# A change to a kernel

A Trainium2 kernel in raw Bass. Each change is traced through the code before it is run; then its result is given, and at the end why.

## The inputs

From the reference program:

~~~python
D_MODEL = 1024
BATCH = 1
SEQ = 256
DEPTH = 1
CHUNK = 128
N_SGU_GROUPS = 8
SGU_WIDTH = D_MODEL
SGU_GROUP_DIM = SGU_WIDTH // N_SGU_GROUPS
N_HEADS = 8
HEAD_DIM = 128
ATTN_WIDTH = N_HEADS * HEAD_DIM
Q_BLOCK = 128
D_FF = -(-8 * D_MODEL // (3 * 256)) * 256
EPS = 1e-6
_IN_SIZES = (SGU_WIDTH, SGU_WIDTH, ATTN_WIDTH, ATTN_WIDTH, ATTN_WIDTH, D_MODEL, D_MODEL, N_HEADS)
IN_WIDTH = sum(_IN_SIZES)
IN_SPLITS = tuple(int(s) for s in np.cumsum(_IN_SIZES)[:-1])
GRID_W = 64
N_MEM = 256
HEAD_DIM_2 = 64
MIX_WIDTH = D_MODEL
POOL_WIDTH = MIX_WIDTH // 4
POOL_WINDOWS = (2, 4, 8, 16)
POOL_GROUP = POOL_WIDTH // len(POOL_WINDOWS)
MLSTM_WIDTH = MIX_WIDTH // 4
MLSTM_HEADS = MLSTM_WIDTH // HEAD_DIM_2
MLSTM_CHUNK = 128
MLSTM_CONV = 5
ATTN_Q_WIDTH = MIX_WIDTH // 2
ATTN_Q_HEADS = ATTN_Q_WIDTH // HEAD_DIM_2
ATTN_KV_HEADS = ATTN_Q_HEADS // 4
ATTN_KV_WIDTH = ATTN_KV_HEADS * HEAD_DIM_2
ROPE_THETA = 10000.0
IN_COLS = sum(IN_SPLITS_2)
CA_HEADS = 4
N_EXPERTS = 16
def setup_inputs(seed=0):
    out = dict(first_inputs(seed))
    for name, value in second_inputs(seed + 1).items():
        if name != "x":
            out[name + "_2"] = value
    return out
def setup_inputs(seed=0):
    import zlib
    import numpy as np
    out = dict(_drawn_inputs(seed))
    spreads = {}
    factors = {'norm_mix_g_2': 2.904,
     'pool_scale_2': 4.181,
     'mlstm_norm_g_2': 6.765,
     'q_norm_g_2': 8.0,
     'k_norm_g_2': 8.0,
     'norm_mem_g_2': 8.0,
     'norm_ffn_g_2': 3.372}
    for name, (base, spread) in spreads.items():
        noise = np.random.default_rng([zlib.crc32(name.encode()), seed]).standard_normal(out[name].shape)
        drawn = base * np.exp(spread * noise) if base else spread * noise
        out[name] = jnp.asarray(drawn.astype(out[name].dtype))
    for name, factor in factors.items():
        out[name] = (out[name] * factor).astype(out[name].dtype)
    return out
~~~

## The kernel

This version passes the check below. Parts that the changes do not touch are left out, as marked.

~~~python
from contextlib import ExitStack
import concourse.bass as bass
from concourse import mybir
F32 = mybir.dt.float32
F32R = mybir.dt.float32r
U8 = mybir.dt.uint8
U32 = mybir.dt.uint32
ACT = mybir.ActivationFunctionType
ALU = mybir.AluOpType
AX = mybir.AxisListType
P = 128
T = 256
D = 1024
KD = 8
UNIT = 2048
NSPLIT = 5
NRAW = 3
# ... lines 18 to 26 left out
POOL_PIECES = ()
GAINED = 24
GROWN = 2.0 ** 64
# ... lines 30 to 36 stand in the diff
    def up(self, *names):
        self.count += 1
        for name in names:
            self.value[name] = self.count
        return self.sem, 1
    def at(self, *names):
        return self.sem, max(self.value.get(name, 0) for name in names)
    def so_far(self):
        return self.sem, self.count
# ... lines 46 to 52 left out
def piece_low(lo, lop, p):
    on_pool = sum(q <= p for q in POOL_PIECES)
    return (lop.sem, on_pool) if p in POOL_PIECES else (lo.sem, p + 1 - on_pool)
# ... lines 56 to 59 left out
def build(nc, ctx, io, out):
    def place(name, shape, dt, at):
        with ExitStack() as below:
            if at:
                below.enter_context(nc.sbuf_tensor(name + "_at", [P, at], U8))
            return below.enter_context(nc.sbuf_tensor(name, shape, dt))
    def sem(name):
        return ctx.enter_context(nc.semaphore(name))
    def at(kb):
        return int((kb - 0.5) * 1024)
    def low(kb):
        return int(kb * 1024)
    X = place("X", [P, 2, D], F32, 0)
    CON = place("CON", [P, NCON], F32, low(8))
# ... lines 74 to 90 left out
    RAW = [place(f"RAW{i}", [P, UNIT], F32, at(95 + 8 * i)) for i in range(NRAW)]
    XN = place("XN", [P, 2, D], F32, at(119))
    G = [place(f"G{i}", [P, D], F32, at(127 + 4 * i)) for i in range(2)]
    XR = place("XR", [P, 4, 2, 2, P], F32, at(143))
# ... lines 95 to 120 left out
    CV = place("CV", [P, 2, 512], F32, at(203))
# ... lines 122 to 151 left out
    TAP = [place(f"TAP{i}", [P, T], F32, at(kb)) for i, kb in enumerate((193, 194, 131, 132))]
    MS = place("MS", [P, T], F32, at(195))
    NAC = place("NAC", [P, 2, P], F32, at(196))
    SP_ = [place(f"SP{i}", [P, 512], F32, at(kb)) for i, kb in enumerate((151.5, 153.5, 175.5, 127))]
    ST_ = [place(f"ST{i}", [P, 512], F32, at(119 + 2 * i)) for i in range(4)]
    CQ = place("CQ", [P, 4, T], F32, at(195))
    XJ = place("XJ", [P, 512], F32, at(193))
    QR = place("QR", [P, 4, T], F32, at(27))
# ... lines 160 to 166 stand in the diff
    CL = place("CL", [P, T], F32R, at(198))
    CR = place("CR", [P, T], F32R, at(199))
    HT = place("HT", [P, KD, T], F32, at(15))
    RWG = place("RWG", [P, KD, 32], F32, low(8.5))
    LP = [place(f"LP{i}", [P, P], F32, low(9.5 + i / 2)) for i in range(2)]
# ... lines 172 to 181 left out
    SEL0 = place("SEL0", [P, 2, 32], F32, at(16))
# ... lines 183 to 199 left out
    PB = [ctx.enter_context(nc.psum_tensor(f"PB{i}", [P, 512], F32)) for i in range(8)]
    ident = CON[:, 0:128]
# ... lines 202 to 207 left out
    COUNT = CON[:, 1024:1056]
# ... lines 209 to 211 left out
    def small(n=1):
        c = [next(cols) for _ in range(n)]
        return SM[:, c[0]:c[0] + n]
    prod, turn, mixd, moe = (Signal(sem(n)) for n in ("s_product", "s_turned", "s_mixed", "s_expert"))
    hi, act = Signal(sem("s_high")), Signal(sem("s_activated"))
# ... lines 217 to 228 stand in the diff
    s_second = {i: sem(f"s_second{i}") for i in (0, 1, 2, 3, 4, 6, 8, 12, 16, 20)}
    s_third = [sem("s_third0"), sem("s_third1")]
    s_ring = [sem(f"s_ring{j}") for j in range(3)]
    s_half = [sem(f"s_half{i}") for i in range(10)]
    s_end = [sem(f"s_end{i}") for i in range(5)]
    halves = [slice(0, 512), slice(512, 1024)]
    tiles = [slice(0, P), slice(P, T)]
    wfv = WFR[:, 0:T].rearrange("p (k c) -> p k c", k=KD)
    gwv = [w[:, :].rearrange("p (k c) -> p k c", k=KD) for w in (GWH, GWL)]
    def row(name, n):
        return io[name].rearrange("(a n) -> a n", a=1).to_broadcast([P, n])
    def column(name):
        return io[name].rearrange("(n a) -> n a", a=1)
# ... lines 242 to 260 left out
    rn = {n: small() for n in ss}
# ... lines 262 to 271 left out
    rank, ss_last = small(2), small()
# ... lines 273 to 294 left out
    def tensor(e):
# ... lines 296 to 326 left out
        def rtile(u, bank, tile, input_at, name, ah=XTH, al=XTL, between=None):
# ... lines 328 to 337 left out
        def turn_tile(src, tile, banks, waits, frees, name):
            for j in range(2):
                e.wait_ge(*waits[j])
                if frees:
                    e.wait_ge(*frees[j])
                for k in range(4 * j, 4 * j + 4):
# ... lines 344 to 350 stand in the diff
            for t in range(2):
                e.wait_ge(*gps.at(("r", f"x{t}")))
                r = e.matmul(PB[6][:, tiles[t]], rn[f"x{t}"].to_broadcast([P, P]), ident, start=True, stop=True)
# ... lines 354 to 379 left out
        def fox_turn(h):
# ... lines 381 to 385 left out
            i.then_inc(*turn.up(("fox", h)))
# ... lines 387 to 523 left out
        def turn_qk(t):
# ... lines 525 to 528 left out
            i.then_inc(*turn.up(("qk", t)))
# ... lines 530 to 534 left out
        for t in range(2):
# ... lines 536 to 538 left out
            if t == 0:
# ... lines 540 to 543 left out
                i.then_inc(*turn.up("gates"))
# ... lines 545 to 570 left out
        def attn_turn(i):
            e.wait_ge(*(gps if i in (1, 2) else vec).at(("attn_p", i)))
            for j in range(2):
# ... lines 574 to 577 left out
                w.then_inc(*turn.up(("attn", i, j)))
# ... lines 579 to 585 left out
        def scan_scores(h):
            r, qb, kb = half(h), h // 2, 2 + h // 2
            e.wait_ge(*vec.at(("qk", qb), ("qk", kb), *([("scan_w", h - 1, 1)] if h else [])))
# ... lines 589 to 661 left out
        for b in range(2):
            for t in range(2):
                i = e.transpose(PB[b][:, tiles[t]], HS[:, t, b * P:(b + 1) * P], ident)
            i.then_inc(*turn.up(("hs", b)))
# ... lines 666 to 671 left out
        QB, TB, SB = (4, 6), (5, 7), ((0, 1), (2, 3))
        def ca_turn_query(t):
# ... lines 674 to 677 left out
            i.then_inc(*turn.up(("ca_q", t)))
        def ca_scores(t):
            e.wait_ge(*act.at(("ca_qt", t)))
            for j in range(2):
                e.wait_ge(*vec.at(("xq", t, j)))
                for h in (2 * j, 2 * j + 1):
                    i = e.matmul(PB[SB[t][j]][:, (h % 2) * T:(h % 2) * T + T], CQ[:, h, tiles[t]], CK[:, h, :], start=True, stop=True)
                i.then_inc(*mixd.up(("ca_s", t, j)))
        def ca_turn(t):
            for j in range(2):
                for h in (2 * j, 2 * j + 1):
                    e.wait_ge(*vec.at(("ca_p", t, h)))
                    for s in range(2):
                        x = (h % 2) * T + s * P
                        i = e.transpose(PB[SB[t][j]][:, x:x + P], CP[:, 2 * h + s, tiles[t]], ident)
                i.then_inc(*turn.up(("ca_p", t, j)))
        def ca_values(t):
# ... lines 695 to 701 stand in the diff
                if k % 4 == 0:
                    e.wait_ge(*vec.at(("xq", t, k // 4)))
                i = rk(U_CQ + k // 4, k % 4, k, QB[t], XQH, XQL, t, k == 0, k == 7)
# ... lines 705 to 708 left out
        def ca_out(t, n, ks):
            u = U_CO + n
            for k in ks:
                if n == k == 0:
                    e.wait_ge(*vec.at(("ca_o", t)))
                i = rk(u, k, k, SB[t][n], OTH, OTL, t, k == 0, k == 3)
# ... lines 715 to 736 left out
        def keep_busy(b, n):
            for _ in range(n):
                e.matmul(PB[b][:, 0:P], ident, ident, start=True, stop=True)
        def router_parts(t):
            for k in range(KD):
                if k == 0:
                    e.wait_ge(*(vec.at(("ht", t))))
                elif k == 4:
                    e.wait_ge(*(act.at(("ht", t))))
                c = k % 4
# ... lines 747 to 753 stand in the diff
            hv, lv = unit_at(u, 4)
            for k in range(4):
                i = mm3(PB[3 - 3 * n][:, 0:T], OTH[:, k, P:T], OTL[:, k, P:T], hv[:, k, c], lv[:, k, c], k == 0, k == 3)
            i.then_inc(*prod.up(("ca_out", 1, 1 + n), *([("unit", u)] if n else [])))
        def turn_last(part, blocks):
            e.wait_ge(*vec.at(("res", 1, part)))
            for k in blocks:
                i = e.transpose(PB[6 + k // 4][:, (k % 4) * P:(k % 4 + 1) * P], X[:, 1, k * P:(k + 1) * P], ident)
            i.then_inc(*turn.up(("route", 1, part)))
        ca_out(1, 0, range(4))
# ... lines 764 to 784 stand in the diff
            else:
                e.wait_ge(*gps.at(("places", q)))
# ... lines 787 to 795 left out
        def gather_first(k):
            b = 3 + 3 * (k % 2)
# ... lines 798 to 803 stand in the diff
            e.wait_ge(*(vec.at(("y", x - 2, 2)) if x > 1 else vec.at("cols")))
            for k in range(KD):
                for t in range(2):
                    i = e.matmul(PB[3][:, 32 * k:32 * k + 32], X[:, t, k * P:(k + 1) * P], SEL[:, t, 32 * x:32 * x + 32], start=t == 0, stop=t == 1)
# ... lines 808 to 823 left out
        def expert_hidden(x):
            if x == 15:
# ... lines 826 to 832 stand in the diff
        def expert_out(x, m, between=None):
            b = 3 - m % 2
# ... lines 835 to 852 left out
        def combine(x, m):
            g, c = GT[x % 2], slice(T * (m % 2), T * (m % 2) + T)
            late = x == 15 and m >= 2
            banks = [t if late and m == 3 else 4 + 2 * t + m // 2 for t in range(2)]
            for t, b in enumerate(banks):
                if x == 0 and m % 2 == 0:
                    e.wait_ge(*(vec.at(("index", 0)) if b == 4 else vec.at(("sel", 2)) if b == 5 else act.at(("xs", 0, 7)) if b == 6 else vec.at(("sel", 3))))
                    e.matmul(PB[b][:, :], ident, X[:, t, T * m:T * m + 512], start=True, stop=False)
            e.wait_ge(*vec.at(("y", x, m), ("gt", x)))
            for t, b in enumerate(banks):
                stop = late or (x, m) in ((14, 3), (15, 1))
                e.matmul(PB[b][:, c], g[:, tiles[t]], YL[m % 2][:, :], start=False, stop=False)
                e.matmul(PB[b][:, c], g[:, tiles[t]], YH[m % 2][:, :], start=False, stop=stop).then_inc(*moe.up(("comb", x, m, t)))
        def begin_late(m):
            c = slice(T * (m % 2), T * (m % 2) + T)
# ... lines 868 to 874 stand in the diff
            if k + 2 < KD:
                gather_first(k + 2)
# ... lines 877 to 879 left out
        for j in range(2):
            i = e.matmul(PB[3][:, 16 * j:16 * j + 16], REP[:, j, :, :].rearrange("p q c -> p (q c)"), ident[0:16, 0:16], start=True, stop=True)
        i.then_inc(*moe.up("cols"))
        gather(1)
        for x in range(16):
            if x:
                expert_in(x, 0)
                combine(x - 1, 3)
                for k in range(1, KD):
# ... lines 889 to 891 left out
                    if x == 15:
                        if k == 5:
                            e.wait_ge(*gps.at("ones"))
                            e.wait_ge(s_gf, 16)
                            for i in range(2):
                                e.matmul(PB[2 + i][:, :], ONES[:, :], FROW[:, halves[i]], start=True, stop=True).then_inc(*moe.up(("gf", i)))
                        if 2 <= k < KD - 1:
                            if k == 5:
                                e.wait_ge(*act.at(("gf", 0)))
# ... lines 901 to 908 left out
        for m in range(3):
            expert_out(15, m)
            if m < 2:
                keep_busy(2 + m, 5)
# ... lines 913 to 915 left out
                keep_busy(2 + m, 5)
        expert_out(15, 3, lambda: combine(15, 2))
        combine(15, 3)
    def scalar(e):
        done = [0]
        def high(n):
            for _ in range(n):
                p = done[0]
# ... lines 924 to 930 stand in the diff
                elif q == 0:
                    e.wait_ge(*raw_in(u))
                    if u >= NSPLIT:
                        e.wait_ge(*prod.at(("unit", u - NSPLIT)))
                if p == 4 * U_CQ:
                    e.wait_ge(s_gmem, 16)
                src, h, _ = piece_at(p)
                for c, g in with_gain(p):
                    i = e.activation(h[:, c], src[:, c], ACT.Copy, scale=g)
                if not with_gain(p):
                    i = e.activation(h, src, ACT.Copy)
                i.then_inc(*hi.up())
        def squares_in(t, h, name, at_):
            e.wait_ge(*at_)
            e.activation(XN[:, t, halves[h]], X[:, t, halves[h]], ACT.Square, scale=1.0 / 32, accum_out=ss[name][h]).then_inc(*act.up((name, h)))
        def high_turned(t, j, bank, dst, at_, name):
            e.wait_ge(*at_)
            ps = PB[bank][:, :].rearrange("p (k c) -> p k c", k=4)
            e.activation(dst[:, 4 * j:4 * j + 4, tiles[t]], ps, ACT.Copy).then_inc(*act.up((name, t, j)))
# ... lines 950 to 958 left out
        def values_out(half_, t):
# ... lines 960 to 962 left out
            e.activation(VA[:, t, halves[half_]], PB[bank][:, :], ACT.Copy, scale=rn[f"x{t}"]).then_inc(*act.up(("va", half_, t)))
        e.dma_start(GCOL[:, :], io["mix_pre_g"]).then_inc(s_gcol, 16)
        e.wait_ge(*gps.at("mh"))
        e.activation(first_act, MH[:, 0:1], ACT.Square).then_inc(*act.up())
        def high_block(k):
            e.activation(XRH[:, k, :].rearrange("p (t c) -> p t c", t=2), XR[:, k // 2, :, k % 2, :], ACT.Copy).then_inc(*act.up(("xr", k)))
        def high_pair(pr):
            e.activation(XRH[:, 2 * pr:2 * pr + 2, :].rearrange("p k (t c) -> p k t c", t=2), XR[:, pr, :, :, :].rearrange("p t k c -> p k t c"),
                         ACT.Copy).then_inc(*act.up(("xr", 2 * pr), ("xr", 2 * pr + 1)))
# ... lines 972 to 984 stand in the diff
        high(3)
        e.dma_start(CON[:, 0:128], io["con"][:, 0:128]).then_inc(s_id, 16)
        high(4)
        e.dma_start(WFR[:, :], io["wf"]).then_inc(s_wf, 16)
# ... lines 989 to 996 left out
        for pr in range(4):
            e.wait_ge(*vec.at(("n_in", pr)))
            e.activation(XTH[:, 2 * pr:2 * pr + 2, :].rearrange("p k (t c) -> p k t c", t=2),
                         XR[:, pr, :, :, :].rearrange("p t k c -> p k t c"), ACT.Copy).then_inc(*act.up(("xt_in", pr)))
        for t in range(2):
            values_out(1, t)
        def constants_in(b):
            if b == 0:
                e.dma_start(CON[:, 128:NCON], io["con"][:, 128:NCON]).then_inc(s_rest, 16)
                e.dma_start(SGC[:, :], io["sgc"]).then_inc(s_c, 16)
            elif b == 1:
                e.dma_start(WT[:, :, :], io["wsp"]).then_inc(s_c, 16)
                e.dma_start(BSP[:, :, :], io["bsp"].rearrange("(a g t) -> a g t", a=1, g=8).to_broadcast([P, 8, P])).then_inc(s_c, 16)
            elif b == 2:
                e.dma_start(RW[:, :, :], io["rw"]).then_inc(s_c, 16)
                e.dma_start(RG[:, :], io["rg"]).then_inc(s_c, 16)
            elif b == 3:
                e.dma_start(PIOTA[:, :], io["piota"]).then_inc(s_c, 16)
        def joined(dst, bank, name, scale=1.0):
# ... lines 1016 to 1032 left out
        def fox_turn(h):
            e.wait_ge(*turn.at(("fox", h)))
# ... lines 1035 to 1037 left out
        def fox_scores(h):
            i = h % 2
            nm, rs, _ = fox_small[h]
            e.wait_ge(*vec.at(("fox_s", h, 0)))
            if h > 1:
                e.wait_ge(*turn.at(("fox", h - 2)))
# ... lines 1044 to 1071 left out
        e.dma_start(MEM[:, :, :], io["mem"]).then_inc(s_mem, 16)
# ... lines 1073 to 1078 left out
        for t in range(2):
            nmu, ms, _ = vn_small[t]
# ... lines 1081 to 1126 left out
        e.dma_start(GWR[:, :], io["wgates"]).then_inc(s_gw, 16)
# ... lines 1128 to 1168 left out
        e.dma_start(CW[:, :, :], io["cw"]).then_inc(s_c2, 16)
        e.dma_start(PSC[:, :], io["psc"]).then_inc(s_c2, 16)
        e.dma_start(PWB[:, :, :], io["pwb"]).then_inc(s_c2, 16)
        e.wait_ge(*turn.at(("mix", 1, 1)))
        e.dma_start(AG[:, :, :, :], io["ag"]).then_inc(s_c2, 16)
# ... lines 1174 to 1199 left out
        def turn_qk(t):
            e.wait_ge(*turn.at(("qk", t)))
            e.activation(QKT[:, 0:4, tiles[t]], PB[2][:, :].rearrange("p (c x) -> p c x", c=4), ACT.Copy)
            e.activation(QKT[:, 4, tiles[t]], PB[3][:, 0:P], ACT.Copy).then_inc(*act.up(f"qkt{t}"))
# ... lines 1204 to 1240 left out
        def attn_scores(i):
            nm, rs = at_small[i]
            e.wait_ge(*vec.at(("attn_m", i)))
            if i > 1:
                e.wait_ge(*turn.at(("attn", i - 2, 1)))
# ... lines 1246 to 1255 left out
        def attn_turn(i):
            for j in range(2):
                e.wait_ge(*turn.at(("attn", i, j)))
# ... lines 1259 to 1261 left out
        def memory_values(q):
            c, t = divmod(q, 2)
            e.wait_ge(*prod.at(("cv", q)))
            e.activation(CV[:, t, T * c:T * c + T], PB[6][:, 0:T], ACT.Copy).then_inc(*act.up(("cv", q)))
        memory_values(0)
        for pr, bank in ((0, 1), (1, 0)):
# ... lines 1268 to 1284 left out
        e.dma_start(GMEM[:, :], io["norm_mem_g_2"]).then_inc(s_gmem, 16)
# ... lines 1286 to 1298 left out
        e.dma_start(COUNT, io["iota"][:, 0:32]).then_inc(s_iota, 16)
# ... lines 1300 to 1312 left out
        def cross_squares(t):
            for h in range(2):
# ... lines 1315 to 1317 left out
                e.activation(XJ[:, :], X[:, t, halves[h]], ACT.Square, scale=1.0 / 32, accum_out=ss[f"me{t}"][h]).then_inc(*act.up((f"me{t}", h)))
# ... lines 1319 to 1324 left out
        QB, TB, SB = (4, 6), (5, 7), ((0, 1), (2, 3))
        def ca_query(t):
            e.wait_ge(*prod.at(("ca_q", t)))
            e.wait_ge(*gps.at(("r", f"me{t}")))
            e.activation(QR[:, :, tiles[t]], PB[QB[t]][:, :].rearrange("p (h c) -> p h c", h=4), ACT.Copy, scale=rn[f"me{t}"]).then_inc(*act.up(("ca_q", t)))
        def ca_turn_query(t):
            e.wait_ge(*turn.at(("ca_q", t)))
            e.activation(CQ[:, :, tiles[t]], PB[TB[t]][:, :].rearrange("p (h c) -> p h c", h=4), ACT.Copy).then_inc(*act.up(("ca_qt", t)))
        def ca_scores(t):
            nm, rs = ca_small[t]
            for j in range(2):
                e.wait_ge(*vec.at(("ca_m", t, j)))
                for h in (2 * j, 2 * j + 1):
                    e.activation(CP[:, 2 * h:2 * h + 2, tiles[t]], PB[SB[t][j]][:, (h % 2) * T:(h % 2) * T + T].rearrange("p (s c) -> p s c", s=2),
                                 ACT.Exp, scale=SC, bias=nm[:, h:h + 1], accum_out=rs[:, h:h + 1]).then_inc(*act.up(("ca_e", t, h)))
# ... lines 1340 to 1346 stand in the diff
        ca_query(0)
        high(2)
# ... lines 1349 to 1358 left out
        def squares(t, h):
            e.wait_ge(*vec.at(("res", t, max(h, 1 - t))))
            if t or h:
# ... lines 1362 to 1385 stand in the diff
            e.wait_ge(*moe.at(("first", k)))
            e.activation(XS[0][:, k, :], PB[3 + 3 * (k % 2)][:, 0:32], ACT.Copy, scale=RG[:, k:k + 1]).then_inc(*act.up(("xs", 0, k)))
        def expert_hidden(x):
            e.wait_ge(*moe.at(("chunk", x, 15)))
            if x:
                e.wait_ge(*turn.at(("sg", x - 1)))
            e.activation(SG[:, :], PB[0][:, :], ACT.Silu).then_inc(*act.up(("sg", x)))
            e.wait_ge(*turn.at(("sg", x)))
# ... lines 1394 to 1405 left out
        for k in range(KD):
            gather_first(k)
            if k == 4:
                e.wait_ge(*vec.at(("places", 3)))
                e.dma_start(IOTA[:, :], io["iota"]).then_inc(s_iota, 16)
        for x in range(16):
            if x == 14:
                e.wait_ge(*vec.at(("xs", 15)))
                e.dma_start(FROW[:, :], io["final_norm_g_2"].rearrange("(a n) -> a n", a=1)).then_inc(s_gf, 16)
            if x == 15:
                e.wait_ge(*moe.at(("chunk", 15, 11)))
                for i in range(2):
                    e.wait_ge(*moe.at(("gf", i)))
                    e.activation(GF[:, halves[i]], PB[2 + i][:, :], ACT.Copy).then_inc(*act.up(("gf", i)))
# ... lines 1420 to 1422 left out
        def part_squares(t, m, at_, before):
# ... lines 1424 to 1426 left out
            e.activation(SG[:, c], PB[4 + 2 * t + m // 2][:, c], ACT.Square, scale=1.0 / 32, accum_out=MS3[:, t, m - 1:m]).then_inc(*act.up(("part", t, m)))
# ... lines 1428 to 1434 left out
        e.wait_ge(*act.at(("part", 1, 2)))
        e.activation(SG[:, 0:T], PB[0][:, T:2 * T], ACT.Square, scale=1.0 / 32, accum_out=MS3[:, 0, 2:3]).then_inc(*act.up(("part", 0, 3)))
# ... lines 1437 to 1440 left out
    def vector(e):
        done = [0]
        def low(n):
            for _ in range(n):
                p = done[0]
                done[0] += 1
                if p not in POOL_PIECES:
                    src, h, l = piece_at(p)
                    e.wait_ge(hi.sem, p + 1)
                    if p == 4 * U_CQ:
                        e.wait_ge(s_gmem, 16)
                    for c, g in with_gain(p):
                        i = e.scalar_tensor_tensor(out=l[:, c], in0=src[:, c], scalar=g, in1=h[:, c].bitcast(F32), op0=ALU.mult, op1=ALU.subtract)
                    if not with_gain(p):
                        i = e.tensor_tensor(l, src, h.bitcast(F32), ALU.subtract)
                    i.then_inc(*lo.up())
        def low_turned(t, j, bank, h, l, name):
            ps = PB[bank][:, :].rearrange("p (k c) -> p k c", k=4)
            e.wait_ge(*act.at((name, t, j)))
            e.tensor_tensor(l[:, 4 * j:4 * j + 4, tiles[t]], ps, h[:, 4 * j:4 * j + 4, tiles[t]].bitcast(F32), ALU.subtract).then_inc(*vec.up((name, t, j)))
# ... lines 1461 to 1465 left out
        def prenorm(t, name, g, gain_value, out_name):
# ... lines 1467 to 1470 left out
            for h in range(2):
                c = halves[h]
                e.scalar_tensor_tensor(out=XN[:, t, c], in0=X[:, t, c], scalar=rn[name], in1=G[g][:, c], op0=ALU.mult, op1=ALU.mult).then_inc(*vec.up((out_name, t, h)))
        def postnorm(t, name, g, gain_value, out_name):
# ... lines 1475 to 1481 left out
            for h in range(2):
                c = halves[h]
                e.scalar_tensor_tensor(out=X[:, t, c], in0=XN[:, t, c], scalar=rn[name], in1=X[:, t, c], op0=ALU.mult, op1=ALU.add).then_inc(*vec.up((out_name, t, h)))
        def low_block(k):
            e.wait_ge(*act.at(("xr", k)))
            e.tensor_tensor(XRL[:, k, :].rearrange("p (t c) -> p t c", t=2), XR[:, k // 2, :, k % 2, :],
                            XRH[:, k, :].rearrange("p (t c) -> p t c", t=2).bitcast(F32), ALU.subtract).then_inc(*vec.up(("xr", k)))
        def low_pair(pr):
            e.wait_ge(*act.at(("xr", 2 * pr)))
            e.tensor_tensor(XRL[:, 2 * pr:2 * pr + 2, :].rearrange("p k (t c) -> p k t c", t=2), XR[:, pr, :, :, :].rearrange("p t k c -> p k t c"),
                            XRH[:, 2 * pr:2 * pr + 2, :].rearrange("p k (t c) -> p k t c", t=2).bitcast(F32),
# ... lines 1493 to 1503 stand in the diff
        low(7)
        for t in range(2):
# ... lines 1506 to 1509 left out
        for pr in range(4):
            scaled_rows = XR[:, pr, :, :, :].rearrange("p t k c -> p k t c")
# ... lines 1512 to 1514 left out
        for pr in range(4):
            e.wait_ge(*act.at(("xt_in", pr)))
            e.tensor_tensor(XTL[:, 2 * pr:2 * pr + 2, :].rearrange("p k (t c) -> p k t c", t=2), XR[:, pr, :, :, :].rearrange("p t k c -> p k t c"),
                            XTH[:, 2 * pr:2 * pr + 2, :].rearrange("p k (t c) -> p k t c", t=2).bitcast(F32),
                            ALU.subtract).then_inc(*vec.up(*([("xt_in", pr // 2)] if pr % 2 else [])))
        def joined(dst, bank, name, scale=1.0):
# ... lines 1521 to 1651 left out
            e.tensor_tensor(g[:, :], g[:, :], PB[b0][:, 0:T], ALU.add).then_inc(*vec.up(("up", f, 0)))
            e.wait_ge(*act.at(("up", f, 1)))
            e.tensor_tensor(v[:, :], v[:, :], PB[b0 + 1][:, 0:T], ALU.add).then_inc(*vec.up(("up", f, 1)))
# ... lines 1655 to 1682 left out
        def rotary_squares(t):
            ms, _ = rot_small[t]
            e.wait_ge(*act.at(("rt", t)))
            e.tensor_reduce(ms, rt, AX.X, ALU.add).then_inc(*vec.up())
            e.wait_ge(*vec.so_far())
            e.tensor_scalar(ms, ms, 1.0 / 64, EPS, op0=ALU.mult, op1=ALU.add).then_inc(*vec.up(("rot_ms", t)))
        def rotary(t):
            _, r = rot_small[t]
# ... lines 1691 to 1729 left out
        e.wait_ge(*turn.at("gates"))
# ... lines 1731 to 1749 left out
        def attn_scores(i):
            nm, _ = at_small[i]
            e.wait_ge(*mixd.at(("attn_s", i)))
            for j in range(2):
                e.tensor_reduce(nm[:, 2 * j:2 * j + 2], PB[2 + 2 * (i % 2) + j][:, :].rearrange("p (t s) -> p t s", t=2), AX.X, ALU.max).then_inc(*vec.up())
            e.wait_ge(*vec.so_far())
            e.tensor_scalar(nm, nm, -0.125, None, op0=ALU.mult).then_inc(*vec.up(("attn_m", i)))
        def attn_norm(i):
            _, rs = at_small[i]
# ... lines 1759 to 1843 left out
        e.tensor_reduce(ms, HQ[:, :, :].rearrange("p t (h c) -> p (t h) c", c=64), AX.X, ALU.add).then_inc(*vec.up())
# ... lines 1845 to 1855 left out
        def add_tile(t, bank, kind, name, ns=range(2)):
            for n in ns:
                e.wait_ge(*prod.at((kind, t, n)))
                e.tensor_tensor(X[:, t, halves[n]], X[:, t, halves[n]], PB[bank + n][:, :], ALU.add).then_inc(*vec.up((name, t, n)))
# ... lines 1860 to 1870 left out
        QB, SB = (4, 6), ((0, 1), (2, 3))
        def ca_scores(t):
            nm, rs = ca_small[t]
            for j in range(2):
                c = nm[:, 2 * j:2 * j + 2]
                e.wait_ge(*mixd.at(("ca_s", t, j)))
                e.tensor_reduce(c, PB[SB[t][j]][:, :].rearrange("p (h s) -> p h s", h=2), AX.X, ALU.max).then_inc(*vec.up())
                e.wait_ge(*vec.so_far())
                e.tensor_scalar(c, c, -SC, None, op0=ALU.mult).then_inc(*vec.up(("ca_m", t, j)))
            for j in range(2):
# ... lines 1881 to 1884 left out
                for h in (2 * j, 2 * j + 1):
                    a = CP[:, 2 * h:2 * h + 2, tiles[t]]
                    e.tensor_scalar(a, a, rs[:, h:h + 1], None, op0=ALU.mult).then_inc(*vec.up(("ca_p", t, h)))
        def ca_values(t):
            e.wait_ge(*act.at(("ca_o", t)))
            e.tensor_tensor(OTL[:, :, tiles[t]], PB[QB[t]][:, :].rearrange("p (h c) -> p h c", h=4), OTH[:, :, tiles[t]].bitcast(F32), ALU.subtract).then_inc(*vec.up(("ca_o", t)))
# ... lines 1891 to 1896 left out
        def router_turned(t):
            e.wait_ge(*turn.at(("route", t, 0)))
            e.tensor_copy(HT[:, 0:4, tiles[t]], PB[4 + 2 * t][:, :].rearrange("p (k c) -> p k c", k=4)).then_inc(*vec.up(("ht", t)))
# ... lines 1900 to 1905 stand in the diff
            e.tensor_reduce(nmx, PB[4 + t][:, 0:16], AX.X, ALU.max).then_inc(*vec.up())
            e.wait_ge(*gps.at(("r", f"ro{t}")))
            e.wait_ge(*vec.so_far())
            e.tensor_scalar(nmx, nmx, rn[f"ro{t}"], -1.0, op0=ALU.mult, op1=ALU.mult).then_inc(*vec.up(("aff_m", t)))
        def affinities(t):
            _, rs = af_small[t]
# ... lines 1912 to 1917 left out
        router_turned(0)
        e.wait_ge(*prod.at(("ca_out", 1, 1)))
        e.tensor_tensor(X[:, 1, 512:768], X[:, 1, 512:768], PB[3][:, 0:T], ALU.add).then_inc(*vec.up(("res", 1, 1)))
        first_parts = ss["ro1"][0]
        e.wait_ge(*act.at(("sq", 1, 1)))
        e.scalar_tensor_tensor(out=first_parts, in0=first_parts, scalar=EPS, in1=ss["ro1"][1], op0=ALU.add, op1=ALU.add).then_inc(*vec.up("ro1_parts"))
# ... lines 1924 to 1929 stand in the diff
        logit_max(0)
        logit_max(1)
# ... lines 1932 to 1936 left out
        e.wait_ge(*vec.so_far())
        counted(1)
# ... lines 1939 to 1946 stand in the diff
            s8 = slice(8 * q, 8 * q + 8)
            if q:
# ... lines 1949 to 1957 left out
        e.tensor_tensor(BD[:, 3, :, :], IDXF[:, s8].unsqueeze(1).to_broadcast([16, 16, 8]),
                        ident[0:16, 0:16].unsqueeze(2).to_broadcast([16, 16, 8]), ALU.mult).then_inc(*vec.up(("places", 3)))
# ... lines 1960 to 1970 left out
        def expert_hidden(x):
# ... lines 1972 to 1978 left out
            e.tensor_scalar(GT[x % 2][:, :], IOTA[:, :], COLS[:, 0, x:x + 1], None, op0=ALU.is_equal).then_inc(*vec.up(("gt", x)))
# ... lines 1980 to 1993 left out
        e.wait_ge(*act.at(("gf", 1)))
# ... lines 1995 to 2000 left out
        def scaled(t, m):
            c = slice(0, 512) if m == 1 else slice(512, 768)
            if t == 0:
                e.wait_ge(*act.at(("part", t, m)))
# ... lines 2005 to 2017 left out
        e.wait_ge(*act.at(("part", 0, 3)))
        e.wait_ge(*gps.at("eps"))
        e.wait_ge(*vec.so_far())
        e.tensor_reduce(total, MS3[:, :, :], AX.X, ALU.add).then_inc(*vec.up("total"))
# ... lines 2022 to 2028 left out
    def gpsimd(e):
# ... lines 2030 to 2034 left out
        def low(*pieces):
            for p in pieces:
                src, h, l = piece_at(p)
                e.wait_ge(hi.sem, p + 1)
                e.tensor_tensor(l, src, h.bitcast(F32), ALU.subtract).then_inc(*lop.up())
# ... lines 2040 to 2073 left out
        def attn_norm(i):
            _, rs = at_small[i]
# ... lines 2076 to 2087 left out
        e.wait_ge(*turn.at(("hs", 1)))
# ... lines 2089 to 2092 left out
        e.wait_ge(*mixd.at(("parts", 1)))
# ... lines 2094 to 2098 left out
        for q in range(3):
            s8 = slice(8 * q, 8 * q + 8)
# ... lines 2101 to 2103 left out
            e.tensor_tensor(BD[:, q, :, :], IDXF[:, s8].unsqueeze(1).to_broadcast([16, 16, 8]),
                            ident[0:16, 0:16].unsqueeze(2).to_broadcast([16, 16, 8]), ALU.mult).then_inc(*gps.up(("places", q)))
        e.wait_ge(*vec.at(("places", 3)))
        for j, src in enumerate((IDXF, GATE)):
            w = e.tensor_copy(REP[:, j, :, :], src[:, :].unsqueeze(1).to_broadcast([16, 4, 32]))
        w.then_inc(*gps.up("rep"))
        e.wait_ge(*gps.at("rwg"))
        e.memset(ONES[:, :], 1.0).then_inc(*gps.up("ones"))
# ... lines 2112 to 2123 stand in the diff
        e.dma_start(RAW[2][:, :], io["wst"][2]).then_inc(s_w[2], 16)
        for t in range(2):
            e.dma_start(X[:, t, :], io["x"][t * P:(t + 1) * P, :]).then_inc(s_x[t], 16)
# ... lines 2127 to 2134 left out
        def fill(first):
            n = dict(FIRST_FILL)[first]
            slot, q = divmod(first, 4)
            c = slice(UNIT * q, UNIT * (q + n))
            e.dma_start(RING[slot][:, c], weights_of(0, SLOT_OF.index(slot))[:, c]).then_inc(s_fill[first], 16)
        for u in range(3, NU):
            unit_split(u - NRAW)
            e.dma_start(RAW[u % NRAW][:, :], io["wst"][u]).then_inc(s_w[u % NRAW], 16)
# ... lines 2143 to 2147 left out
            elif u == NU - 4:
                e.wait_ge(*mixd.at(("scan_v", 3)))
                fill(14)
                e.wait_ge(*turn.at(("attn", 3, 1)))
# ... lines 2152 to 2155 left out
            elif u == NU - 2:
                e.wait_ge(*turn.at(("hs", 1)))
                fill(19)
        e.wait_ge(*vec.at("og"))
        fill(12)
        fill(11)
        e.wait_ge(*prod.at(("unit", NU - 5)))
        fill(22)
        unit_split(NU - 2)
        fill(10)
        unit_split(NU - 1)
        fill(8)
        fill(9)
        e.wait_ge(*prod.at(("unit", NU - 4)))
# ... lines 2170 to 2177 stand in the diff
        fill(0)
        def part(x, g, q, n, s):
            c = slice(UNIT * q, UNIT * (q + n))
            e.dma_start(RING[SLOT_OF[g]][:, c], weights_of(x, g)[:, c]).then_inc(s, 16)
        def whole(x, j):
            e.dma_start(PAIR[SLOT_OF[2 * j] // 2][:, :], io["wgu"][2 * x + j] if j < 2 else io["wdn"][x]).then_inc(s_ring[j], 16)
        for q in range(4):
            e.wait_ge(*moe.at(("chunk", 0, q)))
            part(1, 0, q, 1, s_second[q])
        for q in (0, 2):
            e.wait_ge(*moe.at(("chunk", 0, 5 + q)))
            part(1, 1, q, 2, s_second[4 + q])
# ... lines 2190 to 2224 left out
def lay_out(inputs):
    import numpy as np
    def tiles(w, k, c):
# ... lines 2228 to 2239 left out
        both = np.stack([c, s]).astype(f32).reshape(2, 2, P, 64)
# ... lines 2241 to 2345 left out
def kernel(**inputs):
# ... lines 2347 to 2351 left out
    arrays, io = {}, {}
    for name, a in lay_out(inputs).items():
        a = _np.ascontiguousarray(a)
        arrays[f"in_{name}_dram"] = a
        io[name] = nc.dram_tensor(f"in_{name}_dram", a.shape, _mybir.dt.from_np(a.dtype), kind="ExternalInput").ap()
# ... lines 2357 to 2360 left out
~~~

## The check

Each version is built for the chip and then run in the instruction-level simulator with its race detector on. The run must end, and the outputs must be finite and agree with the reference within bounds. A version can fail by a data race, a semaphore race, a deadlock, NaN or inf, wrong values, a read of memory that it has not written, or a refusal by the build. The simulator fills memory that was never written with NaN and refuses most reads of bytes that still belong to an earlier tile. The race detector takes semaphore waits and drains, with what follows from them, as order. Queue order serves between TensorE's matmuls and transposes, except in the row-tile case below; on another engine it does not order a compute instruction's write after an earlier compute instruction's read, whatever the distance. It also counts as data races, when nothing orders them, two engines on one PSUM bank and 32-partition quadrant, reads included; two matmuls from different row tiles of one tiling mode into one bank and quadrant; and two Pool instructions in which different Q7 cores both read or both write the same 16 partitions, the cores being counted from each operand's start partition. A wait on an engine's compute instruction covers its earlier compute instructions. Most reads of SBUF or PSUM bytes last written under another tensor's name are refused, padding included.

## Change 1, to the kernel above

~~~diff
--- before.py
+++ after.py
@@ -30,7 +30,7 @@
 HIGH_FFN = (4, 4, 4, 4, 12, 4, 4, 4, 12, 4, 4, 4, 12, 5, 5, 5, 13, 5, 5, 5, 5, 5)
 SLOT_OF = (4, 5, 2, 3, 0, 1)
 FIRST_FILL = ((16, 2), (13, 1), (14, 1), (18, 1), (15, 1), (19, 1), (22, 2), (12, 1), (10, 1), (8, 1), (9, 1),
-              (2, 2), (4, 2), (11, 1), (20, 2), (6, 2), (0, 2))
+              (2, 2), (4, 2), (11, 1), (20, 1), (21, 1), (6, 2), (0, 2))
 class Signal:
     def __init__(self, sem):
         self.sem, self.count, self.value = sem, 0, {}
@@ -160,7 +160,7 @@
     XQH = place("XQH", [P, KD, T], F32R, at(15))
     XQL = place("XQL", [P, KD, T], F32R, at(23))
     CP = place("CP", [P, 8, T], F32, at(15))
-    CPT = place("CPT", [P, 2, 4, T], F32, at(191))
+    CPT = [place(f"CPT{t}", [P, 4, T], F32, at(kb)) for t, kb in enumerate((191, 199))]
     OTH = place("OTH", [P, 4, T], F32R, at(23))
     OTL = place("OTL", [P, 4, T], F32R, at(27))
     WFR = place("WFR", [P, 384], F32, at(131))
@@ -217,12 +217,12 @@
     lo, vec = Signal(sem("s_low")), Signal(sem("s_formed"))
     lop, gps = Signal(sem("s_low_pool")), Signal(sem("s_pooled"))
     s_x = [sem(f"s_x{i}") for i in range(2)]
-    s_xt = [sem(f"s_xt{i}") for i in range(3)]
+    s_xt = [sem(f"s_xt{i}") for i in range(2)]
     s_id, s_gcol, s_c, s_wf, s_bf, s_rest, s_mem = (sem(n) for n in ("s_id", "s_gcol", "s_c", "s_wf", "s_bf", "s_rest", "s_mem"))
     s_g = [sem("s_g0"), sem("s_g1")]
     s_gmem = sem("s_gmem")
     s_gw, s_c2, s_iota, s_gf, s_out = (sem(n) for n in ("s_gw", "s_c2", "s_iota", "s_gf", "s_out"))
-    s_first = [sem(f"s_first{q}") for q in range(4)]
+    s_first = [sem(f"s_first{q}") for q in range(2)]
     s_next = [sem(f"s_next{i}") for i in range(2)]
     s_w = [sem(f"s_w{i}") for i in range(NRAW)]
     s_fill = {first: sem(f"s_fill{first}") for first, n in FIRST_FILL}
@@ -344,7 +344,7 @@
                     i = e.transpose(PB[banks[j]][:, (k % 4) * P:(k % 4 + 1) * P], src[:, tile, k * P:(k + 1) * P], ident)
                 i.then_inc(*turn.up((name, tile, j)))
         e.wait_ge(*gps.at("warm"))
-        for _ in range(13):
+        for _ in range(14):
             e.matmul(PB[4][:, 0:P], WARM[:, :], WARM[:, :], start=True, stop=True)
         def norm_factors():
             e.wait_ge(s_id, 16)
@@ -695,7 +695,7 @@
             e.wait_ge(*act.at(("ca_pt", t, 1)))
             for h in range(4):
                 for s in range(2):
-                    i = e.matmul(PB[QB[t]][:, h * P:(h + 1) * P], CV[:, s, P * h:P * h + P], CPT[:, t, h, s * P:(s + 1) * P], start=s == 0, stop=s == 1)
+                    i = e.matmul(PB[QB[t]][:, h * P:(h + 1) * P], CV[:, s, P * h:P * h + P], CPT[t][:, h, s * P:(s + 1) * P], start=s == 0, stop=s == 1)
             i.then_inc(*mixd.up(("ca_v", t)))
         def ca_query(t, ks):
             for k in ks:
@@ -747,7 +747,7 @@
                 i = e.matmul(PB[4 + t][32 * c:32 * c + 32, 0:P], RWG[:, k, :], HT[:, k, tiles[t]], start=k < 4, stop=k >= 4)
             i.then_inc(*mixd.up(("parts", t)))
         def router_logits(t):
-            e.wait_ge(*act.at(("parts", t)))
+            e.wait_ge(*vec.at(("parts", t)))
             e.matmul(PB[4 + t][:, 0:16], LP[t][:, :], PICK, start=True, stop=True).then_inc(*mixd.up(("logits", t)))
         def ca_out_last(n):
             u, c = U_CO + 1, slice(T * n, T * n + T)
@@ -764,21 +764,22 @@
         ca_out_last(0)
         turn_tile(X, 0, (4, 5), [vec.at(("res", 0, j)) for j in range(2)], None, "route")
         ca_out_last(1)
+        turn_last(1, (4, 5))
         turn_last(0, range(4))
-        turn_last(1, (4, 5))
         turn_last(2, (6, 7))
         e.wait_ge(*gps.at("rwg"))
         router_parts(0)
         router_parts(1)
         router_logits(0)
         router_logits(1)
+        keep_busy(7, 4)
         for t in range(2):
             if t == 0:
                 e.wait_ge(*vec.at(("res", 1, 0)))
             e.wait_ge(*vec.at(("aff", t)))
             e.matmul(PB[2][:, tiles[t]], AFF[:, t, 0:1].to_broadcast([P, P]), ident, start=True, stop=True).then_inc(*mixd.up(("row", t)))
             e.transpose(PB[4][0:16, tiles[t]], AFF[:, t, :], ident).then_inc(*turn.up(("aff", t)))
-            keep_busy(7, 6 if t else 2)
+        keep_busy(7, 5)
         def places(q):
             if q == 3:
                 e.wait_ge(*vec.at(("places", q)))
@@ -798,6 +799,8 @@
             if k > 1:
                 e.wait_ge(*act.at(("xs", 0, k - 2)))
             for t in range(2):
+                if k == 0:
+                    e.wait_ge(*vec.at(("sel0", t)))
                 i = e.matmul(PB[b][:, 0:32], X[:, t, k * P:(k + 1) * P], SEL0[:, t, :], start=t == 0, stop=t == 1)
             i.then_inc(*moe.up(("first", k)))
         def gather(x):
@@ -826,7 +829,7 @@
                 e.wait_ge(*act.at(("gf", 1)))
                 keep_busy(3, 5)
             e.wait_ge(*vec.at(("sgm", x)))
-            e.wait_ge(*(vec.at("sel0") if x == 0 else act.at(("gf", 0)) if x == 15 else vec.at(("y", x - 1, 3))))
+            e.wait_ge(*(vec.at(("sel0", 1)) if x == 0 else act.at(("gf", 0)) if x == 15 else vec.at(("y", x - 1, 3))))
             for j in range(4):
                 i = e.transpose(PB[2][:, j * P:(j + 1) * P], SG[:, j * P:(j + 1) * P], ident)
             i.then_inc(*turn.up(("sg", x)))
@@ -868,7 +871,6 @@
             for t in range(2):
                 e.wait_ge(*vec.at(("late", t)))
                 e.matmul(PB[t if m == 3 else 5 + 2 * t][:, c], ident, XL[:, t, c], start=True, stop=False)
-        e.wait_ge(*vec.at("sel0"))
         gather_first(0)
         for k in range(KD):
             expert_in(0, k)
@@ -924,7 +926,8 @@
                 done[0] += 1
                 u, q = divmod(p, 4)
                 if u == 0:
-                    e.wait_ge(s_first[min(q, 2)], 16)
+                    if q % 2 == 0:
+                        e.wait_ge(s_first[q // 2], 16)
                 elif u == 1:
                     if q % 2 == 0:
                         e.wait_ge(s_next[q // 2], 16)
@@ -972,13 +975,13 @@
         e.wait_ge(s_gcol, 16)
         high(1)
         e.wait_ge(s_xt[0], 16)
-        for k in range(2):
-            high_block(k)
+        high_block(0)
+        high(1)
+        high_block(1)
+        high(1)
+        high_pair(1)
         high(1)
         e.wait_ge(s_xt[1], 16)
-        high_pair(1)
-        high(2)
-        e.wait_ge(s_xt[2], 16)
         high_pair(2)
         high(1)
         high_pair(3)
@@ -1340,7 +1343,7 @@
         def ca_turn(t):
             for j in range(2):
                 e.wait_ge(*turn.at(("ca_p", t, j)))
-                e.activation(CPT[:, t, 2 * j:2 * j + 2, :], PB[SB[t][j]][:, :].rearrange("p (h c) -> p h c", h=2), ACT.Copy).then_inc(*act.up(("ca_pt", t, j)))
+                e.activation(CPT[t][:, 2 * j:2 * j + 2, :], PB[SB[t][j]][:, :].rearrange("p (h c) -> p h c", h=2), ACT.Copy).then_inc(*act.up(("ca_pt", t, j)))
         def ca_values(t):
             e.wait_ge(*mixd.at(("ca_v", t)))
             e.activation(OTH[:, :, tiles[t]], PB[QB[t]][:, :].rearrange("p (h c) -> p h c", h=4), ACT.Copy).then_inc(*act.up(("ca_o", t)))
@@ -1362,24 +1365,22 @@
                 e.wait_ge(*act.at(("sq", t, h - 1) if h else ("sq", 0, 1)))
             c = halves[h] if t == 0 or h == 0 else slice(256 * h + 256, 256 * h + 512)
             e.activation(PB[1][:, 0:c.stop - c.start], X[:, t, c], ACT.Square, scale=1.0 / 32, accum_out=ss_last if h == 2 else ss[f"ro{t}"][h]).then_inc(*act.up(("sq", t, h)))
-        def router_turned(t):
-            e.wait_ge(*turn.at(("route", t, 1 + t)))
-            e.activation(HT[:, 4:8, tiles[t]], PB[5 + 2 * t][:, :].rearrange("p (k c) -> p k c", k=4), ACT.Copy).then_inc(*act.up(("ht", t)))
-        def router_parts(t):
-            e.wait_ge(*mixd.at(("parts", t)))
-            e.activation(LP[t][:, :], PB[4 + t][:, 0:P], ACT.Copy).then_inc(*act.up(("parts", t)))
+        def router_turned(t, part, n):
+            k = 2 * (part - 1) if t else 0
+            e.wait_ge(*turn.at(("route", t, part)))
+            e.activation(HT[:, 4 + k:4 + k + n, tiles[t]], PB[5 + 2 * t][:, k * P:(k + n) * P].rearrange("p (k c) -> p k c", k=n),
+                         ACT.Copy).then_inc(*act.up(("ht", t)))
         def affinities(t):
             e.wait_ge(*vec.at(("aff_m", t)))
             e.activation(AFF[:, t, :], PB[4 + t][:, 0:16], ACT.Exp, bias=af_small[t][0], scale=rn[f"ro{t}"], accum_out=af_small[t][1]).then_inc(*act.up(("aff", t)))
         for h in range(2):
             squares(0, h)
         squares(1, 0)
-        router_turned(0)
+        router_turned(0, 1, 4)
         squares(1, 1)
+        router_turned(1, 1, 2)
+        router_turned(1, 2, 2)
         squares(1, 2)
-        router_turned(1)
-        router_parts(0)
-        router_parts(1)
         affinities(0)
         affinities(1)
         def gather_first(k):
@@ -1493,11 +1494,12 @@
                             ALU.subtract).then_inc(*vec.up(("xr", 2 * pr), ("xr", 2 * pr + 1)))
         e.wait_ge(s_gcol, 16)
         low(1)
-        for k in range(2):
-            low_block(k)
+        low_block(0)
+        low(1)
+        low_block(1)
         low(1)
         low_pair(1)
-        low(2)
+        low(1)
         low_pair(2)
         low(1)
         low_pair(3)
@@ -1900,6 +1902,9 @@
         def counted(t):
             e.scalar_tensor_tensor(out=CMP[:, :], in0=PB[2][:, 0:T], scalar=AFF[:, t, 0:1], in1=ORDER[:, P - P * t:384 - P * t],
                                    op0=ALU.subtract, op1=ALU.is_gt, accum_out=rank[:, t:t + 1]).then_inc(*vec.up())
+        def router_parts(t):
+            e.wait_ge(*mixd.at(("parts", t)))
+            e.tensor_copy(LP[t][:, :], PB[4 + t][:, 0:P]).then_inc(*vec.up(("parts", t)))
         def logit_max(t):
             nmx, _ = af_small[t]
             e.wait_ge(*mixd.at(("logits", t)))
@@ -1924,6 +1929,8 @@
         e.wait_ge(*prod.at(("ca_out", 1, 2)))
         e.tensor_tensor(X[:, 1, 768:1024], X[:, 1, 768:1024], PB[0][:, 0:T], ALU.add).then_inc(*vec.up(("res", 1, 2)))
         router_turned(1)
+        router_parts(0)
+        router_parts(1)
         e.wait_ge(*act.at(("sq", 1, 2)))
         e.wait_ge(*vec.at("ro1_parts"))
         e.tensor_tensor(first_parts, first_parts, ss_last, ALU.add).then_inc(*vec.up(("ms", "ro1")))
@@ -1939,8 +1946,7 @@
         e.wait_ge(s_iota, 16)
         e.wait_ge(*vec.so_far())
         for t in range(2):
-            w = e.tensor_scalar(SEL0[:, t, :], COUNT, rank[:, t:t + 1], rn[f"ro{t}"], op0=ALU.is_equal, op1=ALU.mult)
-        w.then_inc(*vec.up("sel0"))
+            e.tensor_scalar(SEL0[:, t, :], COUNT, rank[:, t:t + 1], rn[f"ro{t}"], op0=ALU.is_equal, op1=ALU.mult).then_inc(*vec.up(("sel0", t)))
         tables = [PB[4][0:16, 0:T], AFT[0][:, :], AFT[1][:, :], AFT[0][:, :]]
         e.wait_ge(*turn.at(("aff", 1)))
         for q in range(4):
@@ -2112,12 +2118,10 @@
         e.memset(MS3[:, :, 3:4], EPS).then_inc(*gps.up("eps"))
         power(r_all, total, vec.at("total"), "r_all")
     def sync(e):
-        for t in range(2):
-            c = slice(512 * t, 512 * t + 512)
-            e.dma_start(RAW[0][:, c], io["wst"][0][:, c]).then_inc(s_first[t], 16)
-            e.dma_start(XR[:, t, :, :, :], io["xt"][:, t, :, :, :]).then_inc(s_xt[t], 16)
-        e.dma_start(RAW[0][:, 1024:2048], io["wst"][0][:, 1024:2048]).then_inc(s_first[2], 16)
-        e.dma_start(XR[:, 2:4, :, :, :], io["xt"][:, 2:4, :, :, :]).then_inc(s_xt[2], 16)
+        for i in range(2):
+            c = slice(1024 * i, 1024 * i + 1024)
+            e.dma_start(RAW[0][:, c], io["wst"][0][:, c]).then_inc(s_first[i], 16)
+            e.dma_start(XR[:, 2 * i:2 * i + 2, :, :, :], io["xt"][:, 2 * i:2 * i + 2, :, :, :]).then_inc(s_xt[i], 16)
         for i in range(2):
             c = slice(1024 * i, 1024 * i + 1024)
             e.dma_start(RAW[1][:, c], io["wst"][1][:, c]).then_inc(s_next[i], 16)
@@ -2170,8 +2174,10 @@
         fill(2)
         e.wait_ge(*prod.at(("unit", NU - 3)))
         fill(4)
+        e.wait_ge(*mixd.at(("ca_s", 1, 1)))
+        fill(20)
         e.wait_ge(*mixd.at(("ca_v", 1)))
-        fill(20)
+        fill(21)
         e.wait_ge(*prod.at(("unit", NU - 2)))
         fill(6)
         e.wait_ge(*prod.at(("unit", NU - 1)))
~~~

### Trace

1. Hunks in order.
- FIRST_FILL: (20, 2) becomes (20, 1), (21, 1); one more `s_fill` semaphore.
- CPT becomes CPT0 at(191) and CPT1 at(199), each [P, 4, T] F32.
- `s_xt` goes from 3 to 2, `s_first` from 4 to 2.
- Warm-up: 14 matmuls into PB[4].
- tensor `ca_values` reads CPT[t].
- `router_logits` waits on vec ("parts", t).
- `turn_last` order is 1, 0, 2 (PB[7], PB[6], PB[7]); `keep_busy(7, 4)` before the loop, `keep_busy(7, 5)` after it.
- `gather_first(0)` waits ("sel0", t); `expert_hidden` waits ("sel0", 1); the old "sel0" wait goes.
- scalar `high`: new `s_first` waits; start reordered; `ca_turn` writes CPT[t].
- scalar `router_turned` split in parts; `router_parts` leaves ScalarE.
- vector: start reordered; `router_parts` added (PB[4+t] to LP[t]); "sel0" per t.
- sync: two RAW[0] and two XR loads; fill(20) after ("ca_s", 1, 1), fill(21) after ("ca_v", 1).

2. Start loads. i=0 loads RAW[0][:, 0:1024] and XR pairs 0, 1; i=1 loads 1024:2048 and pairs 2, 3. `high` waits `s_first[0]` at p=0 and `s_first[1]` at p=2, matching four 512-column pieces. `high_block(0)`, `high_block(1)` read pair 0 and `high_pair(1)` pair 1, all after `s_xt[0]`; pairs 2, 3 follow `s_xt[1]`. Each semaphore gets one DMA of 16.

3. Start counts. Scalar before `high_pair(2)`: old 1+2 = 3, new 1+1+1+1 = 4? The new order is high(1), block 0, high(1), block 1, high(1), pair 1, high(1), pair 2, high(1), pair 3, high(3): 5 before pair 3. The old order is high(1), blocks, pair 1, high(2), pair 2, high(1), pair 3: 4 before pair 3. Scalar therefore runs one more piece than before, going by the diff: removed `high(2)`, added three `high(1)` lines, of which one is the context line "high(1)" before `s_xt[1]`. That line is unchanged, so the old code had it too: old 1+1+2+1 = 5, new 1+1+1+1+1 = 5. The totals agree.

4. Vector: old low(1), blocks, low(1), pair 1, low(2), pair 2, low(1) = 5; new 1+1+1+1+1 = 5. Every `low` waits `hi.sem >= p+1`, and each `low_block`/`low_pair` waits on act ("xr", k). Scalar waits only on DMAs for p < 8 (u < NSPLIT), so no cycle forms.

5. CPT bytes. `at(kb)` = (kb−0.5)·1024, 4096 bytes each. CPT0: 195072..199168, as old t=0. CPT1: 203264..207360; CV starts at at(203) = 207360, so they touch without overlapping. Old t=1 sat on 199168..203264, which is CQ's place, at(195). CR at(199) = 203264..204288 shares CPT1's bytes; its users are left out. By name CL/CR belong to the first layer's attention, which precedes the cross-attention through the X chain. CK's place is also left out.

6. Fills. fill(20): slot 5, q=0; fill(21): slot 5, q=1; each UNIT·4 = 8192 bytes. The pair formerly waited for ("ca_v", 1), covering CPT and CQ. With CPT1 moved out of 195..199, a piece over 195..203 would hold CPT1; a piece ending at 199 would hold CPT0. RING's places are left out. Does the printed code order fill(20) after ca_values(0)'s read of CPT0, should it cover 191..199? Sync first waits ("unit", NU−3) and then ("ca_s", 1, 1); a wait on a TensorE instruction covers earlier ones. The order of `ca_values(0)` against `ca_scores(1)` and the unit marks is left out. RING[5] may alternatively begin elsewhere, for example at 191 or 187. The printed lines neither close nor prove this. The consumer's wait on `s_fill[21]` is left out; the semaphores are built from FIRST_FILL.

7. PB[7], tile 1. TensorE: `turn_last(1, (4, 5))` waits vec ("res", 1, 1), writes PB[7][:, 0:256], raises ("route", 1, 1). `turn_last(0, range(4))` writes PB[6]. `turn_last(2, (6, 7))` waits only `vec.at(("res", 1, 2))` and writes PB[7][:, 256:512].

8. Scalar: `router_turned(1, 1, 2)`: k=0, waits ("route", 1, 1), reads PB[5+2·1] = PB[7][:, 0:256] on all 128 partitions. `router_turned(1, 2, 2)`: k=2, waits ("route", 1, 2), reads PB[7][:, 256:512]. Does anything order the first read against the transposes of part 2 into the same bank?

9. Read before write? The transposes wait for vec ("res", 1, 2). That add waits `prod.at(("ca_out", 1, 2))`, and the last act wait before it on vector is `act.at(("sq", 1, 1))`. `squares(1, 1)` is issued before `router_turned(1, 1, 2)` on ScalarE, so that wait does not cover the read. No later act wait stands between lines 1922 and the add.

10. Write before read? The read waits only ("route", 1, 1), count lower than ("route", 1, 2). Earlier scalar waits are vec ("res", 1, 1) at most and turn ("route", 0, 1). None follows from part 2. The old single read waited ("route", 1, 1+t) = part 2, which covered both writes. The Trainium skill, PSUM — Partial Sum Buffer, states that a TensorE write and a ScalarE read collide on one bank and quadrant even at disjoint columns. The check counts this as a data race, and the two accesses are unordered whatever the timing.

11. Remaining places. Vector `router_parts(t)`: `tensor_copy` PSUM to SBUF, fp32, legal; it waits mixd ("parts", t). TensorE's write to PB[4] follows vec ("ht", 0); its write to PB[5] follows act ("ht", 0) from `router_parts(0)`. The logits matmul waits vec ("parts", t), after the copy.

12. Deadlock? Vector `router_parts(0)` needs TensorE past all `turn_last` calls, which need ("res", 1, 2), raised earlier on vector. act ("ht", 1) names the second copy, which covers the first. gps "rwg" is waited on by TensorE before ("parts", 0); gpsimd's printed lines give no dependence of it on ("ms", "ro1"). `squares(1, 2)` waits ("res", 1, 2) and ("sq", 1, 1), both earlier. No cycle appears.

13. `keep_busy(7, 4)` follows `router_parts(1)`, whose k=4 wait on act ("ht", 1) covers both PB[7] reads. `turn_last(0)` waits ("res", 1, 0), covering vector's earlier work on PB[6]. `turn_last(1)` still comes first into PB[7] and now comes before `turn_last(0)`; its wait ("res", 1, 1) is a later vec count than ("res", 1, 0), so the earlier readers stay covered.

14. SEL0: at k=0 each t waits ("sel0", t) before its read; PB[3]'s earlier vector read (("res", 1, 1)) precedes ("sel0", 0). Later k follow both waits. ("sel0", 1) equals the old "sel0" point.

15. Weighing. The PB[7] conflict of steps 7 to 10 is shown fully by printed lines and is unordered on every schedule. The earlier fill(20) is a possible further race on unseen addresses, of the same kind. No build refusal, deadlock or semaphore fault appears before it. The forecast is a data race: ScalarE's read of PB[7][:, 0:256] against the transposes of `turn_last(2, (6, 7))`.

Verdict before the run: it fails with a data race (chance of passing: 6 in 100).

### Result

The version failed with a data race.

~~~text
PsumBankConflict: PSUM bank conflict (core 0): PE WRITE(PB7) and the earlier Activation READ(PB7) both use PSUM bank 7, partitions 0-31, and nothing orders them: the earlier instruction is Activation instruction #726 and engine PE is only synchronized with Activation instructions through #725.
Prior Instruction I-8119 : ACT Activation wait:S[s_turned]>=42 out=[dt.float32@HT_set+1152:[[2048, 128], [256, 2], [1, 128]]] in=[dt.float32@PB7_set:[[512, 128], [1, 256]], 0, 1, 0] func=ActivationFunctionType.Copy  update:S[s_activated]++1
Current Instruction I-3751 :  PE Matmult wait:S[s_formed]>=439 out=[dt.float32@PB7_set+256:[[512, 128], [1, 128]]] in=[dt.float32@CON_set:[[1080, 128], [1, 128]], dt.float32@X_set+1792:[[2048, 128], [1, 128]]] start_tensor_calc=True stop_tensor_calc=True is_transpose=True tile_size=(128, 128) tile_position=(0, 0) 
~~~

## Trying a fix

Steps 7 to 10 found it. ScalarE's #726 is `router_turned(1, 1, 2)`, reading 256 columns of PB7; the TensorE transpose at `PB7_set+256` from `X_set+1792` is block 6 of `turn_last(2, (6, 7))`. It waits only `s_formed`. It needs the first copy's own mark, since ("ht", 1) names the second.

~~~diff
--- before.py
+++ after.py
@@ -758,4 +758,6 @@
         def turn_last(part, blocks):
             e.wait_ge(*vec.at(("res", 1, part)))
+            if part == 2:
+                e.wait_ge(*act.at(("ht", 1, 1)))
             for k in blocks:
                 i = e.transpose(PB[6 + k // 4][:, (k % 4) * P:(k % 4 + 1) * P], X[:, 1, k * P:(k + 1) * P], ident)
@@ -1370,5 +1372,5 @@
             e.wait_ge(*turn.at(("route", t, part)))
             e.activation(HT[:, 4 + k:4 + k + n, tiles[t]], PB[5 + 2 * t][:, k * P:(k + n) * P].rearrange("p (k c) -> p k c", k=n),
-                         ACT.Copy).then_inc(*act.up(("ht", t)))
+                         ACT.Copy).then_inc(*act.up(("ht", t), ("ht", t, part)))
         def affinities(t):
             e.wait_ge(*vec.at(("aff_m", t)))
~~~

The transposes of part 2 now start after ScalarE has read PB7, and the second copy already waits for them. The extra name adds no increment. No cycle forms: the first copy needs ("route", 0, 1) and ("route", 1, 1), both raised by earlier TensorE instructions, and `squares(1, 1)` needs only ("res", 1, 1). The remaining risk is the earlier `fill(20)`, whose ring address is not printed; it is moderate. Chance of passing: 84 in 100.

The patched version passed the check.

The pass confirms that the PB7 conflict is gone and that no further race, deadlock or wrong value followed, the moderate `fill(20)` risk included; the patched version was not run on a chip. The patch cures the fault and keeps the split copy, but gives up overlap of part 2's transposes with the first copy. Restoring the single copy, which waits for part 2, would also order the two accesses but would lose the split (not run). "`squares(1, 1)` needs only ("res", 1, 1)" is false: it also waits act ("sq", 1, 0), which is harmless.

## Why change 1 failed

The deciding rule is in the Trainium skill, "PSUM — Partial Sum Buffer": two engines must not use one bank and quadrant without an order, even on disjoint columns.

Before the change, a single ScalarE read waited `("route", t, 1 + t)`, which for tile 1 is part 2, so it came after both writes.

A chip would be harmed if the two accesses overlapped in time, with a collision error and most likely wrong values read (not run).

The trace in hindsight. Steps 7 to 10 decided it and named the reported pair.

Step 3 has false counts. "old 1+2 = 3" before `high_pair(2)` is 4, and "4 before pair 3" for the old order is 5. "added three `high(1)` lines" is two. "Scalar therefore runs one more piece than before" is false as well. The step itself ends on the right totals, 5 and 5.

Step 5 guessed the users of CR from its name. Step 6 rested on RING's left-out places, and step 13 on the unprinted point of `("res", 1, 0)`.

The second suspicion, the early `fill(20)`, is settled for the check only: the patched version keeps every fill and CPT line of the failing one and shows no race there.

To carry over. When one PSUM evacuation is split so that a part is read early, list the matmuls or transposes still to come into the same bank and quadrant. Each must be ordered after that read or before it, directly or through other waits, or go to another bank or quadrant, even where the columns are disjoint.
